# A change to a kernel

A Trainium2 kernel in Tile for eight cores. Each change is traced through the code before it is run; then its result is given, and at the end why.

## The inputs

From the reference program:

~~~python
D_MODEL = 1024
BATCH = 1
SEQ = 512
DEPTH = 1
MIX_WIDTH = D_MODEL
CONV_WIDTH = D_MODEL // 2
CONV_GROUPS = 8
CONV_GROUP_DIM = CONV_WIDTH // CONV_GROUPS
CONV_KSIZE = 31
GMLP_WIDTH = MIX_WIDTH - CONV_WIDTH
GMLP_HEADS = 8
GMLP_HEAD_DIM = GMLP_WIDTH // GMLP_HEADS
CHUNK = 128
N_GROUPS = 4
EXPERTS_PER_GROUP = 8
N_EXPERTS = N_GROUPS * EXPERTS_PER_GROUP
TOP_K_INNER = 2
D_EXPERT = D_MODEL // 4
N_MOD = 6
EPS = 1e-6
kernel_name = "hybrid_conv_gmlp_hmoe_block"
_drawn_inputs = setup_float32
def setup_float32(seed: int = 0) -> dict:
    key = jax.random.key(0)
    ks = jax.random.split(key, 24)
    f32 = jnp.float32
    L, D = DEPTH, D_MODEL
    n = lambda k, shape, s: jax.random.normal(k, shape, f32) * s
    return {
        "x": n(ks[0], (BATCH, SEQ, D), 1.0),
        "c": n(ks[1], (BATCH, D), 1.0),
        "w_ada": n(ks[2], (L, D, N_MOD * D), 0.5 * D ** -0.5),
        "b_ada": n(ks[3], (L, N_MOD * D), 0.01),
        "g_mix": 1.0 + n(ks[4], (L, D), 0.02),
        "w_in": n(ks[5], (L, D, 2 * MIX_WIDTH), D ** -0.5),
        "conv_w": n(ks[6], (L, CONV_KSIZE, CONV_WIDTH), CONV_KSIZE ** -0.5),
        "conv_b": n(ks[7], (L, CONV_WIDTH), 0.01),
        "conv_ln_g": 1.0 + n(ks[8], (L, CONV_GROUPS, CONV_GROUP_DIM), 0.02),
        "conv_ln_b": n(ks[9], (L, CONV_GROUPS, CONV_GROUP_DIM), 0.01),
        "sgu_ln_g": 1.0 + n(ks[10], (L, GMLP_HEADS, GMLP_HEAD_DIM), 0.02),
        "sgu_ln_b": n(ks[11], (L, GMLP_HEADS, GMLP_HEAD_DIM), 0.01),
        "sgu_w": n(ks[12], (L, GMLP_HEADS, CHUNK, CHUNK), CHUNK ** -0.5),
        "sgu_b": 1.0 + n(ks[13], (L, GMLP_HEADS, CHUNK), 0.1),
        "w_out": n(ks[14], (L, MIX_WIDTH, D), MIX_WIDTH ** -0.5),
        "g_ffn": 1.0 + n(ks[15], (L, D), 0.02),
        "w_coarse": n(ks[16], (L, D, N_GROUPS), D ** -0.5),
        "b_coarse": n(ks[17], (L, N_GROUPS), 0.01),
        "w_fine": n(ks[18], (L, N_GROUPS, D, EXPERTS_PER_GROUP), D ** -0.5),
        "b_fine": n(ks[19], (L, N_GROUPS, EXPERTS_PER_GROUP), 0.01),
        "w_gate": n(ks[20], (L, N_EXPERTS, D, D_EXPERT), D ** -0.5),
        "w_up": n(ks[21], (L, N_EXPERTS, D, D_EXPERT), D ** -0.5),
        "w_down": n(ks[22], (L, N_EXPERTS, D_EXPERT, D), D_EXPERT ** -0.5),
        "g_final": 1.0 + n(ks[23], (D,), 0.02),
    }
def setup_float32(seed=0):
    import zlib
    import numpy as np
    out = dict(_drawn_inputs(seed))
    spreads = {}
    factors = {'b_ada': 4.465,
     'g_mix': 7.957,
     'conv_b': 8.0,
     'conv_ln_g': 8.0,
     'conv_ln_b': 64.0,
     'sgu_ln_g': 8.0,
     'sgu_ln_b': 8.0,
     'sgu_b': 3.194,
     'g_ffn': 5.961,
     'b_coarse': 8.0,
     'b_fine': 8.0,
     'g_final': 8.541}
    for name, (base, spread) in spreads.items():
        noise = np.random.default_rng([zlib.crc32(name.encode()), seed]).standard_normal(out[name].shape)
        drawn = base * np.exp(spread * noise) if base else spread * noise
        out[name] = __import__('jax').numpy.asarray(drawn.astype(out[name].dtype))
    for name, factor in factors.items():
        out[name] = (out[name] * factor).astype(out[name].dtype)
    return out
def setup_inputs():
    return {k: jnp.asarray(v).astype(jnp.bfloat16) for k, v in setup_float32(0).items()}
~~~

## The kernel

This version passes the check below.

~~~python
from concourse import mybir
import concourse.bass as bass
F32 = mybir.dt.float32
BF = mybir.dt.bfloat16
F16 = mybir.dt.float16
ALU = mybir.AluOpType
ACT = mybir.ActivationFunctionType
AX = mybir.AxisListType
GROUPS = [list(range(8))]
ALL8 = ("core_a", "core_b", "hbm")
EPS = 1e-6
W = 96
WIN = (0, 32, 128, 160)
CAP = 32
FULL = 50
WIDE = 1.3359375
def input_shard_spec():
    return {
        "c": (None, ALL8),
        "w_ada": (None, ALL8, None),
        "conv_w": (None, None, ALL8),
        "conv_b": (None, ALL8),
        "conv_ln_g": (None, ALL8, None),
        "conv_ln_b": (None, ALL8, None),
        "sgu_ln_g": (None, ALL8, None),
        "sgu_ln_b": (None, ALL8, None),
        "sgu_w": (None, ALL8, None, None),
        "sgu_b": (None, ALL8, None),
    }
def kernel(tc, ins, outs):
    nc = tc.nc
    with tc.sbuf_pool(name="sb", bufs=1) as P, tc.psum_pool(name="ps", bufs=8) as PP:
        with tc.manual_schedule(engines={mybir.EngineType.PE, mybir.EngineType.Activation, mybir.EngineType.DVE, mybir.EngineType.SP}):
            body(tc, nc, P, PP, ins, outs)
def body(tc, nc, P, PP, ins, outs):
    V, A, T, G, SP = nc.vector, nc.scalar, nc.tensor, nc.gpsimd, nc.sync
    def ps(shape, dt=F32):
        return PP.tile(shape, dt, name="ps", tag="p")
    def exchange(dst, src, stream, **pattern):
        with tc.collective(replica_groups=GROUPS, shared_outs=[dst], sems=1, stream=stream) as cc:
            (r,) = cc.sems
            inc = cc.remote_dma_broadcast_einops(dst, src, remote_sem=r, **pattern)
            cc.wait_inc(r, inc, acquire=[dst])
    def after(later, first):
        tc.add_manual_dep(later.ins, first.ins.name, mybir.DependencyInfo(mybir.DependencyClass.Sync, mybir.DependencyReason.DATA), reason="order")
    c_sb = P.tile([128, 1], BF, name="c_sb")
    SP.dma_start(out=c_sb[:], in_=ins["c"][0].unsqueeze(1))
    ada = P.tile([128, 6144], BF, name="ada", tag="t4")
    SP.dma_start(out=ada[:, 0:2048], in_=ins["w_ada"][0, :, 0:2048])
    stA = P.tile([128, 128], BF, name="stA")
    A.dma_start(out=stA[0:48, :], in_=ins["b_ada"][0].rearrange("(a b) -> a b", b=128))
    A.dma_start(out=stA[48:56, :], in_=ins["g_mix"][0].rearrange("(a b) -> a b", b=128))
    x_sb = P.tile([128, 4, 1024], BF, name="x_sb", tag="t1")
    xv = ins["x"][0].rearrange("(a p) d -> p a d", p=128)
    for h in range(2):
        SP.dma_start(out=x_sb[:, 2 * h:2 * h + 2, :], in_=xv[:, 2 * h:2 * h + 2, :])
    identf = P.tile([128, 128], F32, name="identf")
    V.memset(identf[:], 1.0)
    G.affine_select(out=identf[:], in_=identf[:], pattern=[[1, 128]], compare_op=ALU.is_equal, fill=0.0, base=0, channel_multiplier=-1)
    stB = P.tile([128, 128], BF, name="stB")
    V.memset(stB[:], 0.0)
    G.dma_start(out=stB[0:31, 0:64], in_=ins["conv_w"][0])
    sw = P.tile([128, 128], BF, name="sw")
    G.dma_start(out=sw[:], in_=ins["sgu_w"][0, 0])
    betab = P.tile([128, 64], BF, name="betab")
    G.dma_start(out=betab[:], in_=ins["sgu_ln_b"][0, 0].partition_broadcast(128))
    sb_row = P.tile([1, 128], BF, name="sb_row")
    G.dma_start(out=sb_row[:], in_=ins["sgu_b"][0])
    cb_row = P.tile([1, 64], BF, name="cb_row")
    G.dma_start(out=cb_row[:], in_=ins["conv_b"][0:1, :])
    G.dma_start(out=stB[31:32, 0:64], in_=ins["conv_ln_g"][0])
    G.dma_start(out=stB[32:33, 0:64], in_=ins["conv_ln_b"][0])
    G.dma_start(out=stB[31:32, 64:128], in_=ins["sgu_ln_g"][0])
    stC = P.tile([8, 128], BF, name="stC")
    brow = P.tile([1, 36], BF, name="brow")
    gfr = P.tile([64, 1024], BF, name="gfr")
    sg = P.tile([128, 1], F32, name="sg")
    A.activation(sg[:], c_sb[:], ACT.Sigmoid)
    A.dma_start(out=stC[:], in_=ins["g_ffn"][0].rearrange("(a b) -> a b", b=128))
    A.dma_start(out=brow[:, 0:4], in_=ins["b_coarse"][0:1, :])
    A.dma_start(out=brow[:, 4:36], in_=ins["b_fine"][0:1].rearrange("o g e -> o (g e)"))
    ones = P.tile([128, 128], BF, name="ones")
    V.memset(ones[:], 1.0)
    wz = P.tile([128, 512], BF, name="wz")
    V.memset(wz[:], 0.0)
    def warm(n):
        p = ps([128, 512])
        for i in range(n):
            T.matmul(p[:], lhsT=wz[:, 0:128], rhs=wz[:], start=True, stop=True)
    warm(8)
    mhalf = P.tile([128, 4], F32, name="mhalf")
    V.memset(mhalf[:], -0.5)
    ident = P.tile([128, 128], BF, name="ident")
    V.tensor_copy(out=ident[:], in_=identf[:])
    ca = P.tile([128, 1], F32, name="ca")
    V.tensor_tensor(out=ca[:], in0=sg[:], in1=c_sb[:], op=ALU.mult)
    chl = P.tile([128, 2], BF, name="chl")
    V.tensor_copy(out=chl[:, 0:1], in_=ca[:])
    V.tensor_tensor(out=chl[:, 1:2], in0=ca[:], in1=chl[:, 0:1], op=ALU.subtract)
    stp = ps([128, 56], BF)
    T.transpose(stp[:], stA[0:56, :], ident[0:56, 0:56])
    cols1 = P.tile([128, 56], F32, name="cols1")
    V.tensor_copy(out=cols1[:], in_=stp[:])
    ident16 = P.tile([128, 128], F16, name="ident16")
    V.tensor_copy(out=ident16[:], in_=identf[:])
    ident2 = P.tile([128, 64], F32, name="ident2")
    V.tensor_tensor(out=ident2[:], in0=identf[:, 0:64], in1=identf[:, 64:128], op=ALU.add)
    def partial_mm(lo, n, name):
        p = ps([128, n, 2])
        for m in range(n):
            T.matmul(p[:, m, :], lhsT=ada[:, (lo + m) * 128:(lo + m + 1) * 128], rhs=chl[:], start=True, stop=True)
        return p
    def partial_send(p, n, name, stream):
        mine = P.tile([128, n], F32, name=name + "_mine")
        red = V.tensor_reduce(out=mine[:], in_=p[:], axis=AX.X, op=ALU.add)
        every = P.tile([128, 8, n], F32, name=name + "_every")
        exchange(every[:], mine[:], stream, repeat="R p m -> S p R m")
        return every, red
    def partial_sum(every, lo, n, name):
        mod = P.tile([128, n], F32, name=name)
        V.tensor_reduce(out=mod[:], in_=every[:].rearrange("p r m -> p m r"), axis=AX.X, op=ALU.add)
        V.tensor_tensor(out=mod[:], in0=mod[:], in1=cols1[:, lo:lo + n], op=ALU.add)
        return mod
    pmod1 = partial_mm(0, 16, "mod1")
    every1, red1 = partial_send(pmod1, 16, "mod1", "s0")
    pid = SP.partition_id()
    vpid = V.partition_id()
    wi = P.tile([128, 8, 4, 64], BF, name="wi", tag="u0")
    wiv = ins["w_in"][0].rearrange("(k p) (s c) -> p k s c", p=128, s=4)
    for slot, s in ((0, 0), (1, 1), (2, 3), (3, 2)):
        d = SP.dma_start(out=wi[:, :, slot, :], in_=wiv[:, :, s, bass.ds(pid * 64, 64)])
        if slot == 1:
            after(d, red1)
    SP.dma_start(out=ada[:, 2048:6144], in_=ins["w_ada"][0, :, 2048:6144])
    wrb = P.tile([128, 8, 36], BF, name="wrb")
    wo = P.tile([128, 8, 1024], BF, name="wo", tag="wo")
    wg = P.tile([128, 4, 8, 256], BF, name="wg")
    wu = P.tile([128, 4, 8, 256], BF, name="wu")
    wd = P.tile([128, 4, 2, 1024], BF, name="wd")
    SP.dma_start(out=wrb[:, :, 0:4], in_=ins["w_coarse"][0].rearrange("(k p) g -> p k g", p=128))
    for g in range(4):
        SP.dma_start(out=wrb[:, :, 4 + 8 * g:12 + 8 * g], in_=ins["w_fine"][0, g].rearrange("(k p) e -> p k e", p=128))
    wo_d, ex_d = [], []
    SP.dma_start(out=gfr[:], in_=ins["g_final"][:].partition_broadcast(64))
    for h in range(2):
        wo_d.append(SP.dma_start(out=wo[64 * h:64 * h + 64], in_=ins["w_out"][0, 512 * h:512 * h + 512].rearrange("(r p) n -> p r n", p=64)))
    for e in range(4):
        ex_d.append(SP.dma_start(out=wg[:, e], in_=ins["w_gate"][0, bass.ds(pid + 8 * e, 1)].rearrange("e (k p) f -> p (e k) f", p=128)))
        ex_d.append(SP.dma_start(out=wu[:, e], in_=ins["w_up"][0, bass.ds(pid + 8 * e, 1)].rearrange("e (k p) f -> p (e k) f", p=128)))
        ex_d.append(SP.dma_start(out=wd[:, e], in_=ins["w_down"][0, bass.ds(pid + 8 * e, 1)].rearrange("e (k p) f -> p (e k) f", p=128)))
    xT = P.tile([128, 8, 512], BF, name="xT", tag="t2")
    ssx = P.tile([128, 4], F32, name="ssx")
    junk = P.tile([128, 2, 1024], BF, name="junk", tag="u1")
    def xsq(a, eng):
        if eng is A:
            A.activation(junk[:, 0, :], x_sb[:, a, :], ACT.Square, accum_out=ssx[:, a:a + 1])
        else:
            eng.scalar_tensor_tensor(out=junk[:, 1, :], in0=x_sb[:, a, :], scalar=1.0, in1=x_sb[:, a, :], op0=ALU.mult, op1=ALU.mult, accum_out=ssx[:, a:a + 1])
    vx = P.tile([128, 4], F32, name="vx")
    rsx = P.tile([128, 4], F32, name="rsx")
    rsb = P.tile([128, 512], F32, name="rsb")
    def xT_half(h):
        for kk in range(2):
            p = ps([128, 4, 256], BF)
            for j in range(4):
                for a in range(2):
                    T.transpose(p[:, j, a * 128:(a + 1) * 128], x_sb[:, 2 * h + a, (4 * kk + j) * 128:(4 * kk + j + 1) * 128], ident[:])
            if kk:
                A.copy(xT[:, 4 * kk:4 * kk + 4, h * 256:(h + 1) * 256], p[:])
            else:
                V.tensor_copy(out=xT[:, 4 * kk:4 * kk + 4, h * 256:(h + 1) * 256], in_=p[:])
    def x_rs(h):
        c = slice(2 * h, 2 * h + 2)
        V.tensor_scalar(vx[:, c], ssx[:, c], 1.0 / 1024, EPS, op0=ALU.mult, op1=ALU.add)
        G.tensor_tensor(out=rsx[:, c], in0=vx[:, c], in1=mhalf[:, 0:2], op=ALU.pow)
    def x_rsb(h):
        prb = ps([128, 256])
        for a in range(2):
            T.matmul(prb[:, a * 128:(a + 1) * 128], lhsT=rsx[:, 2 * h + a:2 * h + a + 1].to_broadcast([128, 128]), rhs=identf[:], start=True, stop=True)
        A.copy(rsb[:, 256 * h:256 * h + 256], prb[:])
    xsq(0, A)
    warm(2)
    xT_half(0)
    warm(4)
    xsq(1, V)
    xsq(2, A)
    xT_half(1)
    warm(4)
    x_rs(0)
    mod1 = partial_sum(every1, 0, 16, "mod1")
    s1 = P.tile([128, 8], F32, name="s1")
    V.scalar_tensor_tensor(out=s1[:], in0=mod1[:, 8:16], scalar=1.0, in1=cols1[:, 48:56], op0=ALU.add, op1=ALU.mult)
    sh1 = P.tile([128, 8, 2], BF, name="sh1")
    V.tensor_copy(out=sh1[:, :, 0], in_=mod1[:, 0:8])
    V.tensor_tensor(out=sh1[:, :, 1], in0=mod1[:, 0:8], in1=sh1[:, :, 0], op=ALU.subtract)
    whl = P.tile([128, 8, 2, 256], BF, name="whl", tag="t3")
    wiF = wi[:].rearrange("p k s c -> p k (s c)")
    cz = P.tile([128, 2], F32, name="cz")
    def w_hi(eng, t, k):
        cs = slice(t * 128, (t + 1) * 128)
        if eng is A:
            A.activation(whl[:, k, 0, cs], wiF[:, k, cs], ACT.Copy, scale=s1[:, k:k + 1])
        else:
            V.tensor_scalar(whl[:, k, 0, cs], wiF[:, k, cs], s1[:, k:k + 1], None, op0=ALU.mult)
    def w_lo(eng, t, k):
        cs = slice(t * 128, (t + 1) * 128)
        eng.scalar_tensor_tensor(out=whl[:, k, 1, cs], in0=wiF[:, k, cs], scalar=s1[:, k:k + 1], in1=whl[:, k, 0, cs], op0=ALU.mult, op1=ALU.subtract)
    def w_lo_pool(t):
        cs = slice(t * 128, (t + 1) * 128)
        tmp = P.tile([128, 3, 128], F32, name=f"wtmp{t}")
        G.tensor_tensor(out=tmp[:], in0=wiF[:, 5:8, cs], in1=s1[:, 5:8].unsqueeze(2).to_broadcast([128, 3, 128]), op=ALU.mult)
        G.tensor_tensor(out=whl[:, 5:8, 1, cs], in0=tmp[:], in1=whl[:, 5:8, 0, cs], op=ALU.subtract)
    w_hi(V, 0, 5)
    w_hi(V, 0, 0)
    for k in range(5):
        if k < 4:
            w_hi(V, 0, k + 1)
        w_lo(V, 0, k)
    w_hi(A, 0, 6)
    w_hi(A, 0, 7)
    w_lo_pool(0)
    def zc(t):
        pc = ps([128, 2])
        for k in range(8):
            T.matmul(pc[:], lhsT=wiF[:, k, t * 128:(t + 1) * 128], rhs=sh1[:, k, :], start=(k == 0), stop=(k == 7))
        return pc
    def zmm(t, h):
        p = ps([128, 256])
        for k in range(8):
            for hl in range(2):
                T.matmul(p[:], lhsT=whl[:, k, hl, t * 128:(t + 1) * 128], rhs=xT[:, k, 256 * h:256 * h + 256], start=(k == 0 and hl == 0), stop=(k == 7 and hl == 1))
        return p
    yc = P.tile([128, 544], F16, name="yc")
    V.memset(yc[:, 0:30], 0.0)
    sgm = P.tile([64, 512], F32, name="sgm")
    gvu = P.tile([128, 512], F32, name="gvu")
    z1 = P.tile([128, 512], F32, name="z1")
    z2 = P.tile([128, 512], F32, name="z2")
    def z1_ev(h, p):
        s = slice(256 * h, 256 * h + 256)
        V.tensor_tensor(out=z1[:, s], in0=p[:], in1=rsb[:, s], op=ALU.mult)
        A.activation(sgm[:, s], z1[64:128, s], ACT.Sigmoid, bias=cz[64:128, 0:1])
    def yc_ev(h):
        s = slice(256 * h, 256 * h + 256)
        V.scalar_tensor_tensor(out=yc[0:64, 30 + 256 * h:286 + 256 * h], in0=z1[0:64, s], scalar=cz[0:64, 0:1], in1=sgm[:, s], op0=ALU.add, op1=ALU.mult)
        V.tensor_copy(out=yc[64:128, 29 + 256 * h:285 + 256 * h], in_=yc[0:64, 30 + 256 * h:286 + 256 * h])
    def z2_ev(h, p):
        s = slice(256 * h, 256 * h + 256)
        V.tensor_tensor(out=z2[:, s], in0=p[:], in1=rsb[:, s], op=ALU.mult)
        A.activation(gvu[:, s], z2[:, s], ACT.Gelu_apprx_tanh, bias=cz[:, 1:2])
    pc = zc(0)
    x_rsb(0)
    xsq(3, A)
    p1a = zmm(0, 0)
    V.tensor_reduce(out=cz[:, 0:1], in_=pc[:], axis=AX.X, op=ALU.add)
    x_rs(1)
    for k in range(8):
        w_hi(A, 1, k)
    swm = P.tile([128, 128], BF, name="swm")
    G.affine_select(out=swm[:], in_=sw[:], pattern=[[-1, 128]], compare_op=ALU.is_ge, fill=0.0, base=0, channel_multiplier=1)
    V.tensor_copy(out=stB[0:31, 64:128], in_=stB[0:31, 0:64])
    stq = ps([128, 56], BF)
    T.transpose(stq[:, 0:40], stB[0:40, :], ident[0:40, 0:40])
    T.transpose(stq[:, 40:48], stC[:], ident[0:8, 0:8])
    pw = ps([128, 128], BF)
    T.transpose(pw[:], swm[:], ident[:])
    cols2 = P.tile([128, 48], F32, name="cols2")
    V.tensor_copy(out=cols2[:], in_=stq[:, 0:48])
    wt = P.tile([128, 16], F32, name="wt")
    V.memset(wt[:], 0.0)
    V.tensor_copy(out=wt[0:64, :], in_=cols2[0:64, 0:31:2])
    V.tensor_copy(out=wt[64:128, 0:15], in_=cols2[64:128, 1:31:2])
    dg = P.tile([128, 16, 64], BF, name="dg")
    G.tensor_tensor(out=dg[:], in0=ident2[:].unsqueeze(1).to_broadcast([128, 16, 64]), in1=wt[:].unsqueeze(2).to_broadcast([128, 16, 64]), op=ALU.mult)
    swT = P.tile([128, 128], BF, name="swT")
    V.tensor_copy(out=swT[:], in_=pw[:])
    z1_ev(0, p1a)
    p1b = zmm(0, 1)
    for k in range(5):
        w_lo(V, 1, k)
    w_lo_pool(1)
    yc_ev(0)
    x_rsb(1)
    z1_ev(1, p1b)
    yc_ev(1)
    pb2 = ps([128, 128])
    T.matmul(pb2[64:128, :], lhsT=betab[:], rhs=swT[:], start=True, stop=False)
    T.matmul(pb2[64:128, :], lhsT=ones[0:1, 0:64], rhs=sb_row[:], start=False, stop=True)
    b2 = P.tile([128, 128], F32, name="b2")
    V.tensor_copy(out=b2[64:128], in_=pb2[64:128])
    def group_norm(p, out, nm, act=False):
        st = P.tile([128, 2, 6], F32, name="bnst" + nm)
        mv = P.tile([128, 2, 2], F32, name="bnmv" + nm)
        for a in range(2):
            V.bn_stats(out=st[:, a, :], in_=p[:, a, :])
        for a in range(2):
            V.bn_aggr(out=mv[:, a, :], in_=st[:, a, :])
        ve = P.tile([128, 2], F32, name="bnve" + nm)
        V.tensor_scalar(ve[:], mv[:, :, 1], EPS, None, op0=ALU.add)
        rs = P.tile([128, 2], F32, name="bnrs" + nm)
        G.tensor_tensor(out=rs[:], in0=ve[:], in1=mhalf[:, 0:2], op=ALU.pow)
        if act:
            nb = P.tile([128, 2], F32, name="bnnb" + nm)
        def apply():
            if act:
                V.scalar_tensor_tensor(out=nb[:], in0=mv[:, :, 0], scalar=-1.0, in1=rs[:], op0=ALU.mult, op1=ALU.mult)
            for a in range(2):
                if act:
                    A.activation(out[:, a, :], p[:, a, :], ACT.Identity, bias=nb[:, a:a + 1], scale=rs[:, a:a + 1])
                else:
                    V.tensor_scalar(out[:, a, :], p[:, a, :], mv[:, a, 0:1], rs[:, a:a + 1], op0=ALU.subtract, op1=ALU.mult)
        return apply
    yT = P.tile([128, 512], F32, name="yT")
    ysend = P.tile([128, 8, 2, 64], BF, name="ysend")
    vh = P.tile([128, 4, 64], F16, name="vh")
    mx = P.tile([128, 4, 128], F32, name="mx")
    ch = P.tile([128, 4, 64], F32, name="ch")
    def v_norm(h):
        pv = ps([128, 2, 64])
        for a in range(2):
            T.transpose(pv[:, a, :], gvu[0:64, (2 * h + a) * 128:(2 * h + a + 1) * 128], identf[0:64, 0:64])
        return group_norm(pv, vh[:, 2 * h:2 * h + 2, :], f"v{h}")
    def conv(h):
        pcv = ps([128, 2, 64])
        for a_ in range(2):
            a = 2 * h + a_
            T.matmul(pcv[:, a_, :], lhsT=ones[0:1, :], rhs=cb_row[:], start=True, stop=False)
            for i in range(16):
                T.matmul(pcv[:, a_, :], lhsT=yc[:, a * 128 + 2 * i:a * 128 + 2 * i + 128] if i < 15 else yc[0:64, a * 128 + 30:a * 128 + 158],
                         rhs=dg[:, i, :] if i < 15 else dg[0:64, 15, :], start=False, stop=(i == 15))
        return pcv
    def sgu(h):
        s = slice(256 * h, 256 * h + 256)
        pm = ps([128, 2, 128])
        for a in range(2):
            T.matmul(pm[64:128, a, :], lhsT=vh[:, 2 * h + a, :], rhs=swT[:], start=True, stop=True)
        V.scalar_tensor_tensor(out=mx[64:128, 2 * h:2 * h + 2], in0=pm[64:128], scalar=cols2[64:128, 31:32],
                               in1=b2[64:128].unsqueeze(1).to_broadcast([64, 2, 128]), op0=ALU.mult, op1=ALU.add)
        V.tensor_tensor(out=yT[64:128, s], in0=mx[64:128, 2 * h:2 * h + 2].rearrange("p a t -> p (a t)"), in1=gvu[64:128, s], op=ALU.mult)
        yTv = yT[64:128, s].rearrange("p (s q) -> p s q", s=4)
        hi, lo = ysend[64:128, 4 * h:4 * h + 4, 0, :], ysend[64:128, 4 * h:4 * h + 4, 1, :]
        A.copy(hi, yTv)
        return lambda: V.tensor_tensor(out=lo, in0=yTv, in1=hi, op=ALU.subtract)
    def conv_out(h):
        s = slice(256 * h, 256 * h + 256)
        pct = ps([128, 256])
        for a in range(2):
            T.transpose(pct[0:64, a * 128:(a + 1) * 128], ch[:, 2 * h + a, :], identf[:])
        yTv = yT[0:64, s].rearrange("p (s q) -> p s q", s=4)
        hi, lo = ysend[0:64, 4 * h:4 * h + 4, 0, :], ysend[0:64, 4 * h:4 * h + 4, 1, :]
        A.activation(hi, pct[0:64].rearrange("p (s q) -> p s q", s=4), ACT.Silu, bias=cols2[0:64, 32:33], scale=cols2[0:64, 31:32])
        A.activation(yT[0:64, s], pct[0:64], ACT.Silu, bias=cols2[0:64, 32:33], scale=cols2[0:64, 31:32])
        return lambda: V.tensor_tensor(out=lo, in0=yTv, in1=hi, op=ALU.subtract)
    pc0 = conv(0)
    pc = zc(1)
    p2a = zmm(1, 0)
    V.tensor_reduce(out=cz[:, 1:2], in_=pc[:], axis=AX.X, op=ALU.add)
    ap_c0 = group_norm(pc0, ch[:, 0:2, :], "c0", True)
    pmod2 = partial_mm(16, 32, "mod2")
    z2_ev(0, p2a)
    ap_c0()
    p2b = zmm(1, 1)
    every2, red2 = partial_send(pmod2, 32, "mod2", "s6")
    after(wo_d[1], red2)
    ap_v0 = v_norm(0)
    z2_ev(1, p2b)
    pre = P.tile([128, 1], F32, name="pre")
    A.activation(pre[:], mhalf[:, 0:1], ACT.Silu)
    pc1 = conv(1)
    ap_v0()
    ap_v1 = v_norm(1)
    lo_c0 = conv_out(0)
    ap_c1 = group_norm(pc1, ch[:, 2:4, :], "c1", True)
    ap_v1()
    warm(4)
    ap_c1()
    lo_s0 = sgu(0)
    lo_s1 = sgu(1)
    lo_c1 = conv_out(1)
    lo_c0()
    lo_s0()
    lo_s1()
    mod2 = partial_sum(every2, 16, 32, "mod2")
    s2 = P.tile([128, 8], F32, name="s2")
    V.scalar_tensor_tensor(out=s2[:], in0=mod2[:, 16:24], scalar=1.0, in1=cols2[:, 40:48], op0=ALU.add, op1=ALU.mult)
    sh2 = mod2[:, 8:16]
    g12 = P.tile([128, 8], F32, name="g12")
    V.tensor_tensor(out=g12[:], in0=mod2[:, 0:8], in1=s2[:], op=ALU.mult)
    wr = P.tile([128, 8, 36], F32, name="wr")
    V.tensor_copy(out=wr[:], in_=wrb[:])
    onesf = P.tile([1, 64], F32, name="onesf")
    V.memset(onesf[:], 1.0)
    browf = P.tile([1, 36], F32, name="browf")
    V.tensor_copy(out=browf[:], in_=brow[:])
    lo_c1()
    prc = ps([64, 36])
    for k in range(8):
        T.matmul(prc[:], lhsT=mod2[:, 8 + k:9 + k].to_broadcast([128, 64]), rhs=wr[:, k, :], start=(k == 0), stop=False)
    T.matmul(prc[:], lhsT=onesf[:], rhs=browf[:], start=False, stop=True)
    yr = P.tile([128, 8, 2, 64], BF, name="yr")
    exchange(yr[:], ysend[:], "s1", rearrange="R p S h q -> S p R h q")
    xTo = P.tile([128, 8, 64], F32, name="xTo")
    V.tensor_copy(out=xTo[:], in_=xT[:, :, bass.ds(vpid * 64, 64)])
    xs2 = P.tile([128, 8, 64], F32, name="xs2")
    V.tensor_tensor(out=xs2[:], in0=xTo[:], in1=s2[:].unsqueeze(2).to_broadcast([128, 8, 64]), op=ALU.mult)
    warm(4)
    rc = P.tile([64, 36], F32, name="rc")
    V.tensor_copy(out=rc[:], in_=prc[:])
    tri = P.tile([128, 128], BF, name="tri")
    G.memset(tri[:], 1.0)
    G.affine_select(out=tri[:], in_=tri[:], pattern=[[1, 128]], compare_op=ALU.is_ge, fill=0.0, base=0, channel_multiplier=-1)
    iota16 = P.tile([128, 256], F16, name="iota16")
    G.iota(iota16[:], pattern=[[1, 256]], base=1, channel_multiplier=0, allow_small_or_imprecise_dtypes=True)
    iotap = P.tile([128, 2], F32, name="iotap")
    G.iota(iotap[:], pattern=[[128, 2]], base=1, channel_multiplier=1, allow_small_or_imprecise_dtypes=True)
    gcst = P.tile([128, 4, 4], F32, name="gcst")
    sgn = P.tile([128, 4, 4], F32, name="sgn")
    rks = P.tile([128, 4, 5], F32, name="rks")
    V.memset(rks[:], -float(CAP))
    rnd = P.tile([128, 1], F32, name="rnd")
    V.memset(rnd[:], -float(CAP))
    steps = P.tile([128, 7], F32, name="steps")
    for k in range(7):
        V.memset(steps[:, k:k + 1], WIDE * CAP * (k + 1) + 0.5)
    for g, b in enumerate((0.0, 129.0, 128.0, 257.0)):
        V.memset(gcst[:, :, g:g + 1], b)
        V.memset(sgn[:, :, g:g + 1], -1.0 if g % 2 else 1.0)
    hd = P.tile([128, 4, 2, 128], BF, name="hd")
    V.memset(hd[:], 0.0)
    selq = P.tile([128, 16], F32, name="selq")
    V.tensor_reduce(out=selq[:], in_=identf[:].rearrange("p (r q) -> p q r", q=16), axis=AX.X, op=ALU.add)
    sel = P.tile([128, 4, 64], BF, name="sel")
    V.memset(sel[:], 0.0)
    for i in range(4):
        V.tensor_copy(out=sel[:, i, i:64:4], in_=selq[:])
    x1 = P.tile([128, 8, 64], F32, name="x1")
    at = P.tile([128, 8, 64], F32, name="at")
    ab = P.tile([128, 8, 64], BF, name="ab")
    al = P.tile([128, 4, 64], BF, name="al")
    sq = P.tile([128, 8, 64], BF, name="sq")
    hh = P.tile([128, 2, 4, 512], BF, name="hh")
    pss = ps([64, 1])
    pl = ps([64, 36])
    def wout(h):
        for j in range(4):
            if h and j == 2:
                post(0)()
            m = 4 * h + j
            pm = ps([128, 64])[:]
            for r in range(8):
                for hl in range(2):
                    mm = T.matmul(pm, lhsT=wo[:, r, m * 128:(m + 1) * 128], rhs=yr[:, r, hl, :], start=(r == 0 and hl == 0), stop=(r == 7 and hl == 1))
                    if m == 0 and r == 0 and hl == 0:
                        first = mm
            V.scalar_tensor_tensor(out=x1[:, m, :], in0=pm, scalar=mod2[:, m:m + 1], in1=xTo[:, m, :], op0=ALU.mult, op1=ALU.add)
            V.scalar_tensor_tensor(out=at[:, m, :], in0=pm, scalar=g12[:, m:m + 1], in1=xs2[:, m, :], op0=ALU.mult, op1=ALU.add)
            if m == 3:
                A.activation(sq[:, 0:4], x1[:, 0:4], ACT.Square)
                A.copy(ab[:, 0:4], at[:, 0:4])
                G.tensor_tensor(out=al[:], in0=at[:, 0:4], in1=ab[:, 0:4], op=ALU.subtract)
            if m == 6:
                A.activation(sq[:, 4:7], x1[:, 4:7], ACT.Square)
            if m == 7:
                A.activation(sq[:, 7], x1[:, 7], ACT.Square)
                A.copy(ab[:, 4:8], at[:, 4:8])
        return first if h == 0 else None
    def plmm(k):
        T.matmul(pl[:], lhsT=at[:, k, :], rhs=wr[:, k, :], start=False, stop=(k == 7))
    def post(h):
        ha = P.tile([64, 512], BF, name=f"ha{h}")
        if h:
            for k in range(4):
                T.matmul(pl[:], lhsT=ab[:, k, :], rhs=wrb[:, k, :], start=(k == 0), stop=False)
                T.matmul(pl[:], lhsT=al[:, k, :], rhs=wrb[:, k, :], start=False, stop=False)
            plmm(4)
            plmm(5)
            for k in range(8):
                T.matmul(pss[:], lhsT=sq[:, k, :], rhs=ones[:, 0:1], start=(k == 0), stop=(k == 7))
            plmm(6)
            plmm(7)
        p = ps([64, 512], BF)
        for j in range(4):
            T.transpose(p[:, j * 128:(j + 1) * 128], ab[:, 4 * h + j, :], ident[:])
        A.copy(ha[:], p[:])
        return lambda: exchange(hh[:, h], ha[:], f"h{h}", repeat="R (q i) d -> S (R q) i d", sizes=dict(i=4))
    first_wo = wout(0)
    wout(1)
    send_h1 = post(1)
    def small(n, name):
        return P.tile([64, n], F32, name=name)
    ve2 = small(1, "ve2")
    ve2_i = V.tensor_scalar(ve2[:], pss[:], 1.0 / 1024, EPS, op0=ALU.mult, op1=ALU.add)
    gt = P.tile([64, 8, 5], F32, name="gt")
    rs2 = small(1, "rs2")
    G.tensor_tensor(out=rs2[:], in0=ve2[:], in1=mhalf[0:64, 0:1], op=ALU.pow)
    V.tensor_copy(out=gt[:, :, 4], in_=rs2[:].to_broadcast([64, 8]))
    L = P.tile([64, 36], F32, name="L")
    V.scalar_tensor_tensor(out=L[:], in0=pl[:], scalar=rs2[:], in1=rc[:], op0=ALU.mult, op1=ALU.add)
    cm = small(1, "cm")
    V.tensor_reduce(out=cm[:], in_=L[:, 0:4], axis=AX.X, op=ALU.max)
    oh = small(4, "oh")
    oh_i = V.tensor_scalar(oh[:], L[:, 0:4], cm[:], None, op0=ALU.is_equal)
    fm = P.tile([64, 8, 4], F32, name="fm")
    V.tensor_tensor(out=fm[:], in0=L[:, 4:36].rearrange("p (g e) -> p e g", g=4), in1=oh[:].unsqueeze(1).to_broadcast([64, 8, 4]), op=ALU.mult)
    fs = small(8, "fs")
    V.tensor_reduce(out=fs[:], in_=fm[:], axis=AX.X, op=ALU.add)
    top = small(8, "top")
    V.max(out=top[:], in_=fs[:])
    msk = small(8, "msk")
    V.tensor_scalar(msk[:], fs[:], top[:, 1:2], None, op0=ALU.is_ge)
    gt_i = V.tensor_tensor(out=gt[:, :, 0:4], in0=msk[:].unsqueeze(2).to_broadcast([64, 8, 4]), in1=oh[:].unsqueeze(1).to_broadcast([64, 8, 4]), op=ALU.mult)
    gr = P.tile([128, 4, 5], F32, name="gr")
    exchange(gr[:], gt[:], "s3", rearrange="R (q i) S g -> S (R q) i g", sizes=dict(i=4))
    send_h1()
    irs = small(1, "irs")
    V.tensor_tensor(out=irs[:], in0=ve2[:], in1=rs2[:], op=ALU.mult)
    cd = small(4, "cd")
    V.tensor_scalar(cd[:], L[:, 0:4], cm[:], None, op0=ALU.subtract)
    ct = small(4, "ct")
    A.activation(ct[:], cd[:], ACT.Tanh, scale=0.5)
    d21 = small(1, "d21")
    V.tensor_tensor(out=d21[:], in0=top[:, 1:2], in1=top[:, 0:1], op=ALU.subtract)
    t21 = small(1, "t21")
    A.activation(t21[:], d21[:], ACT.Tanh, scale=0.5)
    num = small(4, "num")
    V.tensor_scalar(num[:], ct[:], 1.0, None, op0=ALU.add)
    den = small(4, "den")
    V.tensor_scalar(den[:], ct[:], -1.0, 1.0, op0=ALU.mult, op1=ALU.add)
    V.reciprocal(den[:], den[:])
    sm = small(1, "sm")
    V.scalar_tensor_tensor(out=num[:], in0=num[:], scalar=1.0, in1=den[:], op0=ALU.mult, op1=ALU.mult, accum_out=sm[:])
    for d in ex_d[4:6]:
        after(d, first_wo)
    for d in ex_d[6:8]:
        after(d, gt_i)
    pg = small(1, "pg")
    ph = small(1, "ph")
    w12 = small(2, "w12")
    ia = small(8, "ia")
    ib = small(8, "ib")
    gt2 = P.tile([64, 8, 4], F32, name="gt2")
    mks = P.tile([128, 4, 4], BF, name="mks")
    mk_i = V.tensor_tensor(out=mks[:], in0=gr[:, :, 0:4], in1=sgn[:], op=ALU.mult)
    V.tensor_scalar(ph[:], t21[:], 0.5, 0.5, op0=ALU.mult, op1=ALU.add)
    V.reciprocal(pg[:], sm[:])
    V.tensor_scalar(pg[:], pg[:], irs[:], None, op0=ALU.mult)
    cnt6 = P.tile([128, 4, 6], BF, name="cnt6")
    G.tensor_tensor(out=cnt6[:, :, 0:2], in0=gr[:, :, 0:4:2], in1=gr[:, :, 1:4:2], op=ALU.add)
    G.tensor_scalar(cnt6[:, :, 2:6], gr[:, :, 0:4], WIDE, None, op0=ALU.mult)
    g2row = P.tile([128, 1024], F32, name="g2row", tag="g2")
    for h in range(2):
        p = ps([128, 512])
        for j in range(4):
            T.matmul(p[:, j * 128:(j + 1) * 128], lhsT=mod2[:, 24 + 4 * h + j:25 + 4 * h + j].to_broadcast([128, 128]), rhs=identf[:], start=True, stop=True)
        A.copy(g2row[:, h * 512:(h + 1) * 512], p[:])
    x1h = P.tile([64, 1024], BF, name="x1h")
    x1l = P.tile([64, 1024], BF, name="x1l")
    x1f = P.tile([64, 1024], F32, name="x1f", tag="xg")
    for h in range(2):
        p = ps([64, 512])
        for j in range(4):
            T.transpose(p[:, j * 128:(j + 1) * 128], x1[:, 4 * h + j, :], identf[:])
        A.copy(x1h[:, h * 512:(h + 1) * 512], p[:])
        A.copy(x1f[:, h * 512:(h + 1) * 512], p[:])
    warm(1)
    pc2 = ps([128, 22])
    pr = pc2[:, 0:16].rearrange("p (i g) -> p i g", i=4)
    pcn = pc2[:, 16:22]
    T.matmul(pr, lhsT=tri[:], rhs=mks[:], start=True, stop=False)
    for i in range(3):
        T.matmul(pr[:, i + 1:4, :], lhsT=ones[:], rhs=mks[:, i:i + 1, :].to_broadcast([128, 3 - i, 4]), start=False, stop=(i == 2))
    for i in range(4):
        T.matmul(pcn, lhsT=ones[:], rhs=cnt6[:, i, :], start=(i == 0), stop=(i == 3))
    rg = P.tile([128, 4, 4], F32, name="rg")
    V.tensor_tensor(out=rg[:], in0=pr, in1=gcst[:], op=ALU.add)
    V.tensor_tensor(out=rks[:, :, 0:4], in0=pr, in1=mks[:], op=ALU.mult)
    mxc = P.tile([128, 1], F32, name="mxc")
    V.tensor_reduce(out=mxc[:], in_=pcn, axis=AX.X, op=ALU.max)
    V.tensor_tensor(out=rg[:], in0=rg[:], in1=gr[:, :, 0:4], op=ALU.mult)
    rk = P.tile([128, 4], F32, name="rk")
    V.tensor_reduce(out=rk[:], in_=rks[:], axis=AX.X, op=ALU.add)
    V.tensor_tensor(out=w12[:, 1:2], in0=pg[:], in1=ph[:], op=ALU.mult)
    lim = P.tile([128, 1], F32, name="lim")
    V.tensor_scalar(lim[:], mxc[:], FULL + 0.5, 1024.0, op0=ALU.is_le, op1=ALU.mult)
    pos = P.tile([128, 4], F32, name="pos")
    V.tensor_reduce(out=pos[:], in_=rg[:], axis=AX.X, op=ALU.add)
    V.tensor_tensor(out=w12[:, 0:1], in0=pg[:], in1=w12[:, 1:2], op=ALU.subtract)
    rsl = P.tile([128, 4], F32, name="rsl")
    V.scalar_tensor_tensor(out=rsl[:], in0=rk[:], scalar=lim[:], in1=gr[:, :, 4], op0=ALU.is_le, op1=ALU.mult)
    S = P.tile([128, 4, 256], F16, name="S")
    V.tensor_scalar(ia[:], fs[:], top[:, 1:2], w12[:, 0:1], op0=ALU.is_gt, op1=ALU.mult)
    V.tensor_scalar(ib[:], fs[:], top[:, 1:2], w12[:, 1:2], op0=ALU.is_equal, op1=ALU.mult)
    for i in range(4):
        V.tensor_scalar(S[:, i, :], iota16[:], pos[:, i:i + 1], rsl[:, i:i + 1], op0=ALU.is_equal, op1=ALU.mult)
        if i == 0:
            V.tensor_tensor(out=ia[:], in0=ia[:], in1=ib[:], op=ALU.add)
        if i == 1:
            gt2_i = V.tensor_tensor(out=gt2[:], in0=ia[:].unsqueeze(2).to_broadcast([64, 8, 4]), in1=oh[:].unsqueeze(1).to_broadcast([64, 8, 4]), op=ALU.mult)
    for d in ex_d[8:]:
        after(d, gt2_i)
    pos16 = P.tile([128, 4], F16, name="pos16")
    V.scalar_tensor_tensor(out=pos16[:], in0=rk[:], scalar=lim[:], in1=pos[:], op0=ALU.is_le, op1=ALU.mult)
    gg = P.tile([128, 4, 4], F32, name="gg")
    exchange(gg[:], gt2[:], "s4", rearrange="R (q i) S g -> S (R q) i g", sizes=dict(i=4))
    after(G.tensor_tensor(out=x1l[:], in0=x1f[:], in1=x1h[:], op=ALU.subtract), gt2_i)
    X = P.tile([128, 8, 256], BF, name="X", tag="t1")
    def dispatch(between=None):
        for mg in range(2):
            pp = [ps([128, 256]) for _ in range(4)]
            for i, j in [(a, b) for a in range(4) for b in range(4)] if mg == 0 else [(a, b) for b in range(4) for a in range(4)]:
                T.matmul(pp[j][:], lhsT=hh[:, mg, i, j * 128:(j + 1) * 128], rhs=S[:, i, :], start=(i == 0), stop=(i == 3))
            for j in range(4):
                m = 4 * mg + j
                if j % 2:
                    A.activation(X[:, m, :], pp[j][:], ACT.Identity, bias=sh2[:, m:m + 1])
                else:
                    V.tensor_scalar(X[:, m, :], pp[j][:], sh2[:, m:m + 1], None, op0=ALU.add)
            if mg == 0 and between:
                between()
    more = P.tile([128, 1], F32, name="more")
    more_i = P.tile([128, 1], mybir.dt.int32, name="more_i")
    bigc = P.tile([128, 1], F32, name="bigc")
    over = P.tile([128, 7], F32, name="over")
    gr16 = P.tile([128, 4, 4], F16, name="gr16")
    def between():
        V.tensor_reduce(out=bigc[:], in_=pcn[:, 2:6], axis=AX.X, op=ALU.max)
        V.tensor_scalar(over[:], steps[:], bigc[:], None, op0=ALU.is_lt)
        V.tensor_reduce(out=more[:], in_=over[:], axis=AX.X, op=ALU.add)
        V.scalar_tensor_tensor(out=more[:], in0=lim[:], scalar=1.0, in1=more[:], op0=ALU.is_lt, op1=ALU.mult)
        V.tensor_copy(out=gr16[:], in_=gg[:])
    dispatch(between)
    mores = P.tile([128, 8, 1], F32, name="mores")
    exchange(mores[:], more[:], "s5", repeat="R p m -> S p R m")
    yeh = [P.tile([128, 2, 512], BF, name=f"ye{h}", tag=t) for h, t in ((0, "t2"), (1, "ye1"))]
    spare = P.tile([128, 8, 1024], BF, name="spare", tag="wo")
    def gate_up(e):
        p = ps([128, 4, W])
        for t in range(4):
            w = wg if t < 2 else wu
            for k in range(8):
                T.matmul(p[:, t, :], lhsT=w[:, e, k, (t % 2) * 128:(t % 2 + 1) * 128], rhs=X[:, k, WIN[e]:WIN[e] + W], start=(k == 0), stop=(k == 7))
        return p
    sls = [P.tile([128, 2, W], F32, name=f"sl{e}") for e in range(4)]
    ugs = [P.tile([128, 2, W], F32, name=f"ug{e}") for e in range(4)]
    def hidden(e, p):
        sl, ug = sls[e], ugs[e]
        A.activation(sl[:], p[:, 0:2, :], ACT.Silu)
        V.tensor_tensor(out=ug[:], in0=p[:, 2:4, :], in1=grow[:, e:e + 1, :].to_broadcast([128, 2, W]), op=ALU.mult)
        o = WIN[e] % 128
        V.tensor_tensor(out=hd[:, e, :, o:o + W], in0=ug[:], in1=sl[:], op=ALU.mult)
    def down(ye):
        for h, cc in ((0, 0), (0, 1), (1, 0), (1, 1)):
            p = ps([128, 512])
            for j in range(4):
                e, f = 2 * cc + j // 2, j % 2
                T.matmul(p[:], lhsT=hd[:, e, f, :], rhs=wd[:, e, f, h * 512:(h + 1) * 512], start=(j == 0), stop=(j == 3))
            V.tensor_tensor(out=ye[h][:, cc, :], in0=p[:], in1=g2row[:, h * 512:(h + 1) * 512], op=ALU.mult)
    grow = P.tile([128, 4, W], F32, name="grow")
    ST = P.tile([128, 2, 512], BF, name="ST")
    def experts(ST, ye):
        pgr = ps([128, 4, W])
        for e in range(4):
            for i in range(4):
                T.matmul(pgr[:, e, :], lhsT=gr16[:, i, e:e + 1].to_broadcast([128, 128]), rhs=S[:, i, WIN[e]:WIN[e] + W], start=(i == 0), stop=(i == 3))
        A.copy(grow[:], pgr[:])
        pe = gate_up(0)
        ppb = ps([128, 512])
        for i in range(4):
            T.matmul(ppb[:, i * 128:(i + 1) * 128], lhsT=pos16[:, i:i + 1].to_broadcast([128, 128]), rhs=ident16[:], start=True, stop=True)
        for cc in range(2):
            V.tensor_scalar(ST[:, cc, :], ppb[:], iotap[:, cc:cc + 1], None, op0=ALU.is_equal)
        hidden(0, pe)
        for e in range(1, 4):
            hidden(e, gate_up(e))
        down(ye)
    experts(ST[:], yeh)
    V.tensor_reduce(out=more_i[:], in_=mores[:].rearrange("p r m -> p (r m)"), axis=AX.X, op=ALU.max)
    yo = P.tile([128, 2, 4, 512], BF, name="yo", tag="t3")
    yss = [P.tile([128, 4, 512], BF, name=f"ys{h}", tag=f"u{h}") for h in range(2)]
    def combine(h, ys, ST, ye, add):
        pp = [ps([128, 512]) for _ in range(4)]
        if add:
            for i in range(4):
                T.matmul(pp[i][:], lhsT=ident[:], rhs=ys[:, i, :], start=True, stop=False)
        for cc in range(2):
            for i in range(4):
                T.matmul(pp[i][:], lhsT=ST[:, cc, i * 128:(i + 1) * 128], rhs=ye[h][:, cc, :], start=(cc == 0 and not add), stop=(cc == 1))
        for i in range(4):
            p = pp[i]
            if i % 2 == h:
                A.copy(ys[:, i, :], p[:])
            else:
                V.tensor_copy(out=ys[:, i, :], in_=p[:])
    for h in range(2):
        combine(h, yss[h][:], ST[:], yeh, False)
        exchange(yo[:, h], yss[h][:], f"y{h}", rearrange="R (S q) i d -> S (R q) i d", sizes=dict(q=16))
    def owner_sum(h, yo):
        p = ps([64, 512])
        T.matmul(p[:], lhsT=ident[0:64, 0:64], rhs=x1h[:, h * 512:(h + 1) * 512], start=True, stop=False)
        T.matmul(p[:], lhsT=ident[0:64, 0:64], rhs=x1l[:, h * 512:(h + 1) * 512], start=False, stop=False)
        for i in range(4):
            T.matmul(p[:], lhsT=sel[:, i, :], rhs=yo[:, h, i, :], start=False, stop=(i == 3))
        return p
    rounds = nc.values_load(more_i[0:1, 0:1], min_val=0, max_val=7, skip_runtime_bounds_check_because="a sum of seven comparisons is within 0 and 7")
    ysx = spare[:, 0:4, :].rearrange("p (h a) (b d) -> p h (a b) d", h=2, b=2)
    yox = spare[:, 4:8, :].rearrange("p (h a) (b d) -> p h (a b) d", h=2, b=2)
    with tc.If(rounds):
        V.memset(spare[:, 0:4, :], 0.0)
        with tc.For_i(0, rounds) as _:
            sg4 = P.tile([128, 4], F32, name="sg4")
            b4 = P.tile([128, 4], F32, name="b4")
            V.tensor_reduce(out=sg4[:], in_=mks[:], axis=AX.X, op=ALU.add)
            V.tensor_tensor(out=rg[:], in0=gr[:, :, 0:4], in1=gcst[:], op=ALU.mult)
            V.tensor_reduce(out=b4[:], in_=rg[:], axis=AX.X, op=ALU.add)
            V.tensor_scalar(rnd[:], rnd[:], float(CAP), None, op0=ALU.add)
            t4 = P.tile([128, 4], F32, name="t4")
            V.tensor_scalar(t4[:], rk[:], rnd[:], None, op0=ALU.subtract)
            v4 = P.tile([128, 4], F32, name="v4")
            V.tensor_scalar(v4[:], t4[:], 1.0, None, op0=ALU.is_ge)
            V.scalar_tensor_tensor(out=v4[:], in0=t4[:], scalar=float(CAP), in1=v4[:], op0=ALU.is_le, op1=ALU.mult)
            V.scalar_tensor_tensor(out=v4[:], in0=lim[:].to_broadcast([128, 4]), scalar=1.0, in1=v4[:], op0=ALU.is_lt, op1=ALU.mult)
            V.tensor_tensor(out=pos[:], in0=t4[:], in1=sg4[:], op=ALU.mult)
            V.tensor_tensor(out=pos[:], in0=pos[:], in1=b4[:], op=ALU.add)
            V.tensor_tensor(out=pos[:], in0=pos[:], in1=v4[:], op=ALU.mult)
            for i in range(4):
                V.tensor_scalar(S[:, i, :], iota16[:], pos[:, i:i + 1], gr[:, i, 4:5], op0=ALU.is_equal, op1=ALU.mult)
            V.tensor_copy(out=pos16[:], in_=pos[:])
            dispatch()
            experts(ST[:], yeh)
            combine(0, ysx[:, 0], ST[:], yeh, True)
            combine(1, ysx[:, 1], ST[:], yeh, True)
        exchange(spare[:, 4:8, :].rearrange("p a d -> p (a d)"), spare[:, 0:4, :].rearrange("p a d -> p (a d)"), "yx", rearrange="R (S q) f -> S (R q) f", sizes=dict(q=16))
        for h in range(2):
            hs = slice(h * 512, (h + 1) * 512)
            p = owner_sum(h, yox)
            V.tensor_copy(out=x1f[:, hs], in_=p[:])
            V.tensor_copy(out=x1h[:, hs], in_=x1f[:, hs])
            V.tensor_tensor(out=x1l[:, hs], in0=x1f[:, hs], in1=x1h[:, hs], op=ALU.subtract)
    og = P.tile([128, 2, 4, 512], BF, name="og", tag="t4")
    ov = outs[0][0].rearrange("(p i) d -> p i d", i=4)
    xg = P.tile([64, 1024], F32, name="xg", tag="xg")
    fo = P.tile([64, 1024], BF, name="fo")
    ss = P.tile([64, 2], F32, name="ss")
    jk = P.tile([64, 512], BF, name="jk")
    for h in range(2):
        hs = slice(h * 512, (h + 1) * 512)
        p = owner_sum(h, yo)
        A.activation(jk[:], p[:], ACT.Square, accum_out=ss[:, h:h + 1])
        if h == 0:
            V.tensor_tensor(out=xg[:, hs], in0=p[:], in1=gfr[:, hs], op=ALU.mult)
    s3 = small(1, "s3")
    V.tensor_tensor(out=s3[:], in0=ss[:, 0:1], in1=ss[:, 1:2], op=ALU.add)
    V.tensor_scalar(s3[:], s3[:], 1.0 / 1024, EPS, op0=ALU.mult, op1=ALU.add)
    rs3 = small(1, "rs3")
    G.tensor_tensor(out=rs3[:], in0=s3[:], in1=mhalf[0:64, 0:1], op=ALU.pow)
    V.tensor_tensor(out=xg[:, 512:1024], in0=p[:], in1=gfr[:, 512:1024], op=ALU.mult)
    V.tensor_scalar(fo[:, 0:512], xg[:, 0:512], rs3[:], None, op0=ALU.mult)
    A.activation(fo[:, 512:1024], xg[:, 512:1024], ACT.Copy, scale=rs3[:])
    for h in range(2):
        exchange(og[:, h], fo[:, h * 512:(h + 1) * 512], f"o{h}", repeat="R (q i) d -> S (R q) i d", sizes=dict(i=4))
        SP.dma_start(out=ov[:, :, h * 512:(h + 1) * 512], in_=og[:, h])
~~~

## The check

Each version is built for the chip and then run in the instruction-level simulator with its race detector on. The run must end, and the outputs must be finite and agree with the reference within bounds. A version can fail by a data race, a semaphore race, a deadlock, NaN or inf, wrong values, a read of memory that it has not written, or a refusal by the build. The simulator fills memory that was never written with NaN and refuses most reads of bytes that still belong to an earlier tile. Tile gives a tile its slot at its first write; tiles of one tag take their slots in the order in which the code first writes them, while other ready work may be reordered; a deadlock over slots is found when the kernel is built.

## Change 1, to the kernel above

~~~diff
--- before.py
+++ after.py
@@ -694,13 +694,36 @@
     for h in range(2):
         combine(h, yss[h][:], ST[:], yeh, False)
         exchange(yo[:, h], yss[h][:], f"y{h}", rearrange="R (S q) i d -> S (R q) i d", sizes=dict(q=16))
-    def owner_sum(h, yo):
-        p = ps([64, 512])
-        T.matmul(p[:], lhsT=ident[0:64, 0:64], rhs=x1h[:, h * 512:(h + 1) * 512], start=True, stop=False)
-        T.matmul(p[:], lhsT=ident[0:64, 0:64], rhs=x1l[:, h * 512:(h + 1) * 512], start=False, stop=False)
-        for i in range(4):
-            T.matmul(p[:], lhsT=sel[:, i, :], rhs=yo[:, h, i, :], start=False, stop=(i == 3))
-        return p
+    og = P.tile([128, 2, 4, 512], BF, name="og", tag="t4")
+    ov = outs[0][0].rearrange("(p i) d -> p i d", i=4)
+    xg = P.tile([64, 1024], F32, name="xg", tag="xg")
+    fo = P.tile([64, 1024], BF, name="fo")
+    ss = P.tile([64, 2], F32, name="ss")
+    jk = P.tile([64, 512], BF, name="jk")
+    s3 = small(1, "s3")
+    rs3 = small(1, "rs3")
+    def finish(parts, stream):
+        for h in range(2):
+            hs = slice(h * 512, (h + 1) * 512)
+            p = ps([64, 512])
+            T.matmul(p[:], lhsT=ident[0:64, 0:64], rhs=x1h[:, hs], start=True, stop=False)
+            T.matmul(p[:], lhsT=ident[0:64, 0:64], rhs=x1l[:, hs], start=False, stop=False)
+            for y in parts:
+                for i in range(4):
+                    T.matmul(p[:], lhsT=sel[:, i, :], rhs=y[:, h, i, :], start=False, stop=(i == 3 and y is parts[-1]))
+            A.activation(jk[:], p[:], ACT.Square, accum_out=ss[:, h:h + 1])
+            if h == 0:
+                V.tensor_tensor(out=xg[:, hs], in0=p[:], in1=gfr[:, hs], op=ALU.mult)
+        V.tensor_tensor(out=s3[:], in0=ss[:, 0:1], in1=ss[:, 1:2], op=ALU.add)
+        V.tensor_scalar(s3[:], s3[:], 1.0 / 1024, EPS, op0=ALU.mult, op1=ALU.add)
+        G.tensor_tensor(out=rs3[:], in0=s3[:], in1=mhalf[0:64, 0:1], op=ALU.pow)
+        V.tensor_tensor(out=xg[:, 512:1024], in0=p[:], in1=gfr[:, 512:1024], op=ALU.mult)
+        V.tensor_scalar(fo[:, 0:512], xg[:, 0:512], rs3[:], None, op0=ALU.mult)
+        A.activation(fo[:, 512:1024], xg[:, 512:1024], ACT.Copy, scale=rs3[:])
+        for h in range(2):
+            exchange(og[:, h], fo[:, h * 512:(h + 1) * 512], f"{stream}{h}", repeat="R (q i) d -> S (R q) i d", sizes=dict(i=4))
+            SP.dma_start(out=ov[:, :, h * 512:(h + 1) * 512], in_=og[:, h])
+    finish([yo], "o")
     rounds = nc.values_load(more_i[0:1, 0:1], min_val=0, max_val=7, skip_runtime_bounds_check_because="a sum of seven comparisons is within 0 and 7")
     ysx = spare[:, 0:4, :].rearrange("p (h a) (b d) -> p h (a b) d", h=2, b=2)
     yox = spare[:, 4:8, :].rearrange("p (h a) (b d) -> p h (a b) d", h=2, b=2)
@@ -713,7 +736,7 @@
             V.tensor_tensor(out=rg[:], in0=gr[:, :, 0:4], in1=gcst[:], op=ALU.mult)
             V.tensor_reduce(out=b4[:], in_=rg[:], axis=AX.X, op=ALU.add)
             V.tensor_scalar(rnd[:], rnd[:], float(CAP), None, op0=ALU.add)
-            t4 = P.tile([128, 4], F32, name="t4")
+            t4 = P.tile([128, 4], F32, name="rrank")
             V.tensor_scalar(t4[:], rk[:], rnd[:], None, op0=ALU.subtract)
             v4 = P.tile([128, 4], F32, name="v4")
             V.tensor_scalar(v4[:], t4[:], 1.0, None, op0=ALU.is_ge)
@@ -730,32 +753,4 @@
             combine(0, ysx[:, 0], ST[:], yeh, True)
             combine(1, ysx[:, 1], ST[:], yeh, True)
         exchange(spare[:, 4:8, :].rearrange("p a d -> p (a d)"), spare[:, 0:4, :].rearrange("p a d -> p (a d)"), "yx", rearrange="R (S q) f -> S (R q) f", sizes=dict(q=16))
-        for h in range(2):
-            hs = slice(h * 512, (h + 1) * 512)
-            p = owner_sum(h, yox)
-            V.tensor_copy(out=x1f[:, hs], in_=p[:])
-            V.tensor_copy(out=x1h[:, hs], in_=x1f[:, hs])
-            V.tensor_tensor(out=x1l[:, hs], in0=x1f[:, hs], in1=x1h[:, hs], op=ALU.subtract)
-    og = P.tile([128, 2, 4, 512], BF, name="og", tag="t4")
-    ov = outs[0][0].rearrange("(p i) d -> p i d", i=4)
-    xg = P.tile([64, 1024], F32, name="xg", tag="xg")
-    fo = P.tile([64, 1024], BF, name="fo")
-    ss = P.tile([64, 2], F32, name="ss")
-    jk = P.tile([64, 512], BF, name="jk")
-    for h in range(2):
-        hs = slice(h * 512, (h + 1) * 512)
-        p = owner_sum(h, yo)
-        A.activation(jk[:], p[:], ACT.Square, accum_out=ss[:, h:h + 1])
-        if h == 0:
-            V.tensor_tensor(out=xg[:, hs], in0=p[:], in1=gfr[:, hs], op=ALU.mult)
-    s3 = small(1, "s3")
-    V.tensor_tensor(out=s3[:], in0=ss[:, 0:1], in1=ss[:, 1:2], op=ALU.add)
-    V.tensor_scalar(s3[:], s3[:], 1.0 / 1024, EPS, op0=ALU.mult, op1=ALU.add)
-    rs3 = small(1, "rs3")
-    G.tensor_tensor(out=rs3[:], in0=s3[:], in1=mhalf[0:64, 0:1], op=ALU.pow)
-    V.tensor_tensor(out=xg[:, 512:1024], in0=p[:], in1=gfr[:, 512:1024], op=ALU.mult)
-    V.tensor_scalar(fo[:, 0:512], xg[:, 0:512], rs3[:], None, op0=ALU.mult)
-    A.activation(fo[:, 512:1024], xg[:, 512:1024], ACT.Copy, scale=rs3[:])
-    for h in range(2):
-        exchange(og[:, h], fo[:, h * 512:(h + 1) * 512], f"o{h}", repeat="R (q i) d -> S (R q) i d", sizes=dict(i=4))
-        SP.dma_start(out=ov[:, :, h * 512:(h + 1) * 512], in_=og[:, h])
+        finish([yo, yox], "x")
~~~

### Trace

1. The hunks in order.
- Hunk 1 deletes `owner_sum`, moves the creation of `og` (tag `t4`), `xg` (tag `xg`), `fo`, `ss`, `jk`, `s3`, `rs3` ahead of `rounds`, defines `finish(parts, stream)` and calls `finish([yo], "o")` before `values_load`. It touches one PSUM tile per half, streams `o0`/`o1` and DRAM `ov`.
- Hunk 2 renames the loop tile `t4` to `rrank`, [128, 4] F32.
- Hunk 3 drops the folding of `yox` into `x1f`/`x1h`/`x1l` and the tail after the If, and calls `finish([yo, yox], "x")` inside the If on streams `x0`/`x1`.

2. Does the If body run at all? `FULL = 50`, and `lim` is 1024 only when `mxc` is at most 50.5. `cnt6[:, :, 0:2]` holds sums over pairs of experts. 512 tokens times 2 choices over 32 experts average 32 each, so a pair averages 64 and `lim` is 0 on at least one core. `more` then counts the steps `WIDE * CAP * (k + 1) + 0.5` below the largest scaled count, so any such core with an expert above 32 tokens asks for a round. `mores` gathers all eight values and `more_i` is their maximum, so `rounds` is the same on every core and is almost certainly positive. The new If path must therefore be treated as executed, and no core can enter it alone.

3. Tags at the first `finish`. Order of first writes on `t4`: `ada`, then `og` by exchange `o0`. The last readers of `ada` are the matmuls of `partial_mm(16, 32, ...)`, far earlier. On `xg`: `x1f` is written by `A.copy(x1f[...])`, last read by `G.tensor_tensor(out=x1l[:], in0=x1f[:] ...)`, then `xg` is written with h = 0. The old If wrote `x1f` after this point, which would now wait on a slot that `xg` holds; hunk 3 removes those three lines. No reader of `x1f` remains after `xg` takes the slot.

4. The rename. The loop tile had no tag, and an untagged tile's tag is its name, so `t4` shared the one slot of `ada` and `og`. With `og` now written before the If and again inside it, a first write of `t4` would wait for a release of `og` that lies behind the loop. `name="rrank"` gives it a slot of its own; its readers `v4` and `pos` use the Python variable `t4`, which is unchanged. Growth is one small padded slot per partition. A rough total of the tags is near 200 KB against about 208 KiB usable, with more than 5 KiB to spare.

5. The PSUM group in `finish`. First trip, h = 0, parts `[yo]`: `x1h` with start=True, `x1l`, then four `sel` matmuls over `yo[:, 0, i, :]`; stop is true only at i = 3, since `y is parts[-1]`. In the second call, y = `yo` never stops the group, and y = `yox` stops it at i = 3. All ten matmuls write one [64, 512] F32 tile, 2048 bytes, one bank, with a single start. The Trainium skill says the first matmul of a group clears the written-bits of its bank and the rest add, so this sums correctly. No other group is opened in that bank. After the loop, `p` is the tile of h = 1, which `xg[:, 512:1024]` reads; nothing is allocated in PSUM between.

6. Values. Previously `x1 + yox` was split into a new hi/lo pair and `yo` added afterwards. Now `x1h + x1l + yo + yox` goes into fp32 directly. `x1h` and `x1l` still hold the original pair because their overwrite is gone, so nothing is counted twice. `yo` (tag `t3`) has no later claimant and survives the loop. `yox` is `spare[:, 4:8]`, filled by exchange `yx` before the call. The formula is the same.

7. Second writes of scratch. `accum_out=ss[:, h:h + 1]` runs twice: does the second add to the first sum? `ss` is never cleared before its first use, and unwritten bytes are NaN, so an adding write would already have spoiled the earlier version; it overwrites. `s3`, `rs3`, `xg`, `jk` are rewritten by engines in program order with tracked dependencies. `rs3` on Pool reads `s3` from VectorE through the same tracked tile.

8. `fo` is a source of broadcast `o0`/`o1` and is rewritten in the If. Does the second `V.tensor_scalar(fo[:, 0:512], ...)` wait for the first send's read? The broadcast takes `fo` as its operand, and write-after-read on a tile gets a wait. How a send's local completion is counted is not in the printed code. This is the first place where a sent buffer is visibly rewritten, so some risk stays. Between the two lie dispatch, experts, combine and exchange `yx`, but distance alone is not an order.

9. `og` is written by peers twice. Could a fast peer's `x0` broadcast land while a slow core's first `SP.dma_start(out=ov[...], in_=og[:, 0])` still reads `og[:, 0]`? `exchange` declares `shared_outs=[dst]`, and peers wait for a collective's ready signals. A receiver's signal for `x0` falls under the dependencies of `og`, thus behind its local DMA read. The same mechanism protects `yo` over the former `whl` and `og` over `ada`. The first `o0` data is itself acquired by `cc.wait_inc(r, inc, acquire=[dst])` before that DMA. With that, the peer's second write follows the first read.

10. `ov` is written twice. Two DMAs on one queue that write the same bytes are not ordered by the queue; the Trainium skill says only the completion semaphore orders them. For each h the chain is: first DMA out of `og[:, h]` complete, ready signal, peers write `og[:, h]`, `wait_inc` on `x{h}`, second DMA. A DMA's completion includes its DRAM write having landed, so the second write to the same `ov` slice is ordered after the first. The halves are disjoint. The last write holds the full result.

11. Semaphores and streams. `x0` and `x1` do not coincide with `s0, s1, s3, s4, s5, s6, h0, h1, y0, y1, yx, o0, o1`. Each exchange waits on the semaphore that its own `cc.sems` gives it, so likely no `x` wait can be met by an `o` increment. All cores take the same branch (step 2), so every `x` wait has eight senders.

12. Could the build find a cycle? `finish([yo], "o")` depends only on `yo`, `x1h`, `x1l`, `gfr` and slots already released. `values_load` comes later and needs `more_i`, reduced before `combine`. Inside the If the only new tiles are PSUM tiles from eight slots, each read before the next round needs it. `jk`, `fo`, `og` are not re-created. No cycle appears. All operands are legal: Pool touches only SBUF, and every matmul in `finish` reads SBUF bf16.

13. Weighing. The riskiest access is the second remote write of `og`, with the repeated `ov` DMA behind it; `shared_outs=[dst]` and `acquire=[dst]` close it. The rewrite of `fo` after a send leans on tracked dependencies. The slot conflict that the move would cause is removed by `rrank` and by dropping the `x1f` writes. The forecast is a pass, with a data race on `og` or `fo` as the likeliest alternative.

Verdict before the run: it passes the check (chance of passing: 77 in 100).

### Result

The version passed the check.

## Why change 1 passed

A near version deadlocked:

~~~text
concourse.bass_interp.DeadlockException: Deadlock detected!
Tile t4_1488 (needed by I-1470, BassTileLoopBlock from kernel.py::732) is waiting for a slot of tag 't4' (without tag= or offset=, a tile's tag is its name) of pool 'sb' (bufs=1); all of that tag's slots are held by og_1419.
If the tiles on a line above must be live at the same time, raise bufs= for their tag or give some of them another tag.
Core 0, ins I-1786, InstRemoteDMABroadcastHostgenTriggerAnt from kernel.py::42 deadlocked waiting for instruction I-1782, InstTensorCopy from kernel.py::691 to complete in instruction I-1786
[cut]
~~~

From that version to this one:

~~~diff
--- before.py
+++ after.py
@@ -737,5 +737,5 @@
             V.tensor_reduce(out=b4[:], in_=rg[:], axis=AX.X, op=ALU.add)
             V.tensor_scalar(rnd[:], rnd[:], float(CAP), None, op0=ALU.add)
-            t4 = P.tile([128, 4], F32, name="t4")
+            t4 = P.tile([128, 4], F32, name="rrank")
             V.tensor_scalar(t4[:], rk[:], rnd[:], None, op0=ALU.subtract)
             v4 = P.tile([128, 4], F32, name="v4")
~~~

The easiest place to break was the single slot of tag `t4`. A tile without `tag=` or `offset=` takes its name as its tag, which the near version's message states. `ada` and `og` carry `tag="t4"` explicitly, and the loop scratch `P.tile([128, 4], F32, name="t4")` joined them by its name. In the kernel before the change this was harmless: `og` was created and first written after the If, so the loop tile took the slot between `ada` and `og`.

Change 1 writes `og` in `finish([yo], "o")` before the If and again in `finish([yo, yox], "x")` inside it, after the loop. `og` therefore holds the slot across the loop. In the near version the message reports exactly that: the tile `t4_1488`, needed by the loop block, waits for a slot of `t4`, and all of them "are held by og_1419". The slot cannot be released, because `og` is still to be used behind the loop.

The single differing line, `name="rrank"`, gives the scratch its own tag. By the same rule the old `x1f` rewrite in the If could not stay while `x1f` and `xg` share one slot, though no run shown tests it: `x1f` would have kept the slot of tag `xg` until its last use in the If, and the first write of `xg`, now before the If, would have waited for it. Hunk 3 of change 1 removes the rewrite.

On a chip. No chip run of this version is shown, and a pass in the simulator leaves that open.

The trace in hindsight. The forecast was right. Step 4 decided it: it named the shared tag, the `og` written before and inside the If, and the release behind the loop, which the near version's message confirms. Step 3 saw the matching conflict on `xg` but has its direction wrong: `x1f` already had its slot from its first write, so `xg` would have waited for `x1f`, not the reverse. Step 12 is false where it says that the only new tiles inside the If are PSUM tiles: `sg4`, `b4`, the `rrank` tile and `v4` are created in the loop too. Its list of what `finish([yo], "o")` depends on also leaves out `sel`, `ident` and `mhalf`. Steps 8, 9 and 10 rested on ready signals and send completion that the printed code does not show; the run settles them for the simulator only. Step 4's "near 200 KB" is a total without an addition behind it. Step 5's "all ten matmuls" recounts as 2 + 4 + 4 = 10, and step 11's stream names are distinct from `x0` and `x1`.

To carry over. When the first write of a tile whose tag has a single slot (`bufs=1`) moves ahead of a loop and its last use stays behind it, list every tile of the same tag, counting tiles without `tag=` or `offset=` by their name, and check that none is first written in between.
